# A change to a kernel

A Trainium2 kernel in raw Bass. Each change is traced through the code before it is run; then its result is given, and at the end why.

## The inputs

From the reference program:

~~~python
D_MODEL = 1024
BATCH = 1
SEQ = 1024
DEPTH = 2
D_MIX = D_MODEL
HEAD_DIM = 64
D_M = D_MIX // 4
M_HEADS = D_M // HEAD_DIM
M_CHUNK = 64
D_A = D_MIX // 4
A_HEADS = D_A // HEAD_DIM
IDX_HEADS = 4
IDX_DIM = 64
TOPK_MAX = 256
Q_BLOCK = 128
D_S = D_MIX // 2
S_HEADS = D_S // HEAD_DIM
S_GROUPS = 2
S_STATE = 128
S_CONV = 4
S_CHUNK = 64
CONV_DIM = D_S + 2 * S_GROUPS * S_STATE
ROPE_THETA = 500000.0
ROPE_DIM = HEAD_DIM // 4
D_FF = -(-8 * D_MODEL // (3 * 256)) * 256
EPS = 1e-6
N_IN = (4 * D_M + 2 * M_HEADS) + (3 * D_A + IDX_HEADS * IDX_DIM + IDX_DIM + IDX_HEADS) + (D_S + CONV_DIM + S_HEADS)
kernel_name = "hymba_style_mlstm_dsa_ssd_hybrid"
_drawn_inputs = setup_inputs
def setup_inputs(seed: int = 0) -> dict:
    key = jax.random.key(seed)
    ks = jax.random.split(key, 18)
    f32 = jnp.float32
    nrm = lambda k, shape, s: jax.random.normal(k, shape, f32) * s
    x = jax.random.normal(ks[0], (BATCH, SEQ, D_MODEL), f32)
    positions = jnp.broadcast_to(jnp.arange(SEQ, dtype=jnp.int32), (BATCH, SEQ))
    norm_w = 1.0 + nrm(ks[1], (DEPTH, 4, D_MODEL), 0.02)
    w_in = nrm(ks[2], (DEPTH, D_MODEL, N_IN), D_MODEL ** -0.5)
    i_bias = nrm(ks[3], (DEPTH, M_HEADS), 0.1)
    f_bias = jax.random.uniform(ks[4], (DEPTH, M_HEADS), f32, 3.0, 6.0)
    mlstm_gate_bias = jnp.concatenate([i_bias, f_bias], axis=-1)
    mlstm_norm_w = 1.0 + nrm(ks[5], (DEPTH, D_M), 0.02)
    conv_w = nrm(ks[6], (DEPTH, S_CONV, CONV_DIM), S_CONV ** -0.5)
    conv_b = nrm(ks[7], (DEPTH, CONV_DIM), 0.02)
    dt0 = jnp.exp(jax.random.uniform(ks[8], (DEPTH, S_HEADS), f32, math.log(1e-3), math.log(1e-1)))
    dt_bias = dt0 + jnp.log(-jnp.expm1(-dt0))
    a_log = jnp.log(jax.random.uniform(ks[9], (DEPTH, S_HEADS), f32, 1.0, 16.0))
    d_skip = 1.0 + nrm(ks[10], (DEPTH, S_HEADS), 0.1)
    ssd_norm_w = 1.0 + nrm(ks[11], (DEPTH, D_S), 0.02)
    w_out = nrm(ks[12], (DEPTH, D_MIX, D_MODEL), D_MIX ** -0.5)
    w_gate = nrm(ks[13], (DEPTH, D_MODEL, D_FF), D_MODEL ** -0.5)
    w_up = nrm(ks[14], (DEPTH, D_MODEL, D_FF), D_MODEL ** -0.5)
    w_down = nrm(ks[15], (DEPTH, D_FF, D_MODEL), D_FF ** -0.5)
    return {"x": x, "positions": positions, "norm_w": norm_w, "w_in": w_in,
            "mlstm_gate_bias": mlstm_gate_bias, "mlstm_norm_w": mlstm_norm_w,
            "conv_w": conv_w, "conv_b": conv_b, "dt_bias": dt_bias, "a_log": a_log,
            "d_skip": d_skip, "ssd_norm_w": ssd_norm_w, "w_out": w_out,
            "w_gate": w_gate, "w_up": w_up, "w_down": w_down}
def setup_inputs(seed=0):
    import zlib
    import numpy as np
    out = dict(_drawn_inputs(seed))
    spreads = {}
    factors = {}
    for name, (base, spread) in spreads.items():
        noise = np.random.default_rng([zlib.crc32(name.encode()), seed]).standard_normal(out[name].shape)
        drawn = base * np.exp(spread * noise) if base else spread * noise
        out[name] = __import__('jax').numpy.asarray(drawn.astype(out[name].dtype))
    for name, factor in factors.items():
        out[name] = (out[name] * factor).astype(out[name].dtype)
    return out
~~~

## The kernel

This version passes the check below. Parts that the changes do not touch are left out, as marked.

~~~python
from contextlib import ExitStack
import numpy as np
import concourse.bass as bass
from concourse import mybir
F32 = mybir.dt.float32
F32R = mybir.dt.float32r
F16 = mybir.dt.float16
BF16 = mybir.dt.bfloat16
U8 = mybir.dt.uint8
I32 = mybir.dt.int32
ACT = mybir.ActivationFunctionType
ALU = mybir.AluOpType
AX = mybir.AxisListType
P = 128
D = 1024
S = 1024
DEPTH = 2
KT = D // P
NT = S // P
# ... lines 20 to 61 left out
        self.sem, self.per_layer = sem, per_layer
# ... lines 63 to 87 left out
def build(nc, x, positions, norm_w, w_in, gate_b, m_norm_w, conv_w, conv_b, dt_bias, a_log, d_skip, s_norm_w,
# ... lines 89 to 91 left out
    xmid = nc.dram_tensor("xmid_scratch", [S, D], F32).ap()
    ctx = ExitStack()
    with ctx:
# ... lines 95 to 97 left out
        def sig(name, per_layer):
            if name not in signals:
                signals[name] = Signal(ctx.enter_context(nc.semaphore(name)), per_layer)
            return signals[name]
# ... lines 102 to 104 left out
        raw = [sb(f"raw{s}", [P, D]) for s in range(2)]
        over = ExitStack()
        wo_over = [sb(f"wo_raw{k}", [P, D], F32, over) for k in (0, 4, 1, 5)]
        over.close()
        whi = [sb(f"whi{s}", [P, D], F32R) for s in range(2)]
        wlo = [sb(f"wlo{s}", [P, D], F32R) for s in range(2)]
        cst = sb("cst", [P, N_CONST])
        ident = cst[:, K_ID:K_ID + P]
        nrow = [sb(f"nrow{s}", [P, D]) for s in range(2)]
# ... lines 114 to 136 left out
        tap = [ab(f"tap{k}", [P, S]) for k in range(4)]
        score = ab("score", [P, sum(width)])
        smr = ab("smr", [P, S])
        stage = [ab(f"stage{s}", [P, 3 + S]) for s in range(2)]
        ik = ab("ik", [P, S])
# ... lines 142 to 163 left out
        xw = bb("xw", [P, SH, HD])
        wk = bb("wk", [P, MH, HD])
        y = [bb(f"y{k}", [P, SH, HD]) for k in range(2)]
        nd = [bb(f"nd{k}", [P, MH, HD + 1]) for k in range(2)]
        hsq = bb("hsq", [P, MH, HD])
        catr = bb("catr", [P, 768])
        catf = bb("catf", [P, 2, P])
        cmem = bb("cmem", [P, 2, 2, HD + 1])
        smem = bb("smem", [P, SH, HD])
        wohi = {k: bb(f"wohi{k}", [P, D], F32R) for k in (2, 3)}
        wolo = {k: bb(f"wolo{k}", [P, D], F32R) for k in (2, 3)}
        wo_raw6 = bb("wo_raw6", [P, D])
        b_mem.close()
        mix_mem.close()
        d_mem = ExitStack()
        def db(name, shape, dt=F32):
            return sb(name, shape, dt, d_mem)
        mixn = [db(f"mixn{s}", [P, D]) for s in range(2)]
        db("over_gates", [P, 624])
        for k in (0, 1, 4, 5):
            wohi[k] = db(f"wohi{k}", [P, D], F32R)
            wolo[k] = db(f"wolo{k}", [P, D], F32R)
            db(f"over_chunk{k}", [P, NW * P - 2 * D])
        for k in (6, 7):
            wohi[k] = db(f"wohi{k}", [P, D], F32R)
            wolo[k] = db(f"wolo{k}", [P, D], F32R)
        xres = [db(f"xres{s}", [P, D]) for s in range(2)]
        d_mem.close()
        e_mem = ExitStack()
        def eb(name, shape, dt=F32):
            return sb(name, shape, dt, e_mem)
        yacc = eb("yacc", [P, NT, D])
        hhi = [eb(f"hhi{s}", [P, 2, S], F32R) for s in range(2)]
        hlo = [eb(f"hlo{s}", [P, 2, S], F32R) for s in range(2)]
        late = ExitStack()
        late_resid = [sb(f"resid{t}", [P, D], F32, late) for t in (NT - 2, NT - 1)]
        late.close()
        dhi = [eb(f"dhi{s}", [P, D], F32R) for s in range(2)]
        dlo = [eb(f"dlo{s}", [P, D], F32R) for s in range(2)]
        sg = eb("sg", [P, S])
        hf = eb("hf", [P, S])
        own = [eb(f"resid{t}", [P, D]) for t in range(NT - 3)]
        e_mem.close()
        const_in = sig("const_in", 0)
        rot_step = sig("rot_step", 0)
        rot_act = sig("rot_act", 0)
        ident_in = sig("ident_in", 0)
        cs_in = sig("cs_in", 32)
        cleared = sig("cleared", 4)
        n1_in = sig("n1_in", 16)
# ... lines 214 to 220 stand in the diff
        raw_in = [sig("raw_in0", 16 * 47), sig("raw_in1", 16 * 49)]
        w_hi = sig("w_hi", N_UNITS)
        w_lo = sig("w_lo", N_UNITS)
        pj = sig("pj", 4 * FB)
        half_pj = sig("half_pj", 2 * N_PROJ)
        half_ev = sig("half_ev", 2 * N_PROJ)
        spilled = [sig(f"spilled{s}", 16 * 10) for s in range(2)]
        aux_names = [("norm", t) for t in range(NT)] + ["iw", "cw", ("rope", 0), "cum", ("rope", 1), "gbrow", ("rope", 2), "arow"]
        for _m, _n, _after in ((0, 10, ("rope", 3)), (10, 10, ("rope", 4)), (20, 12, ("av", 0))):
            aux_names += [("idx", _m + _i) for _i in range(_n)] + [_after]
        aux_names += ["mcol", ("av", 1), ("rope", 5), ("rope", 6)]
        aux_at = {name: i for i, name in enumerate(aux_names)}
        n_aux = len(aux_names)
        aux_full = [sig(f"aux_full{s}", (n_aux + 1 - s) // 2) for s in range(2)]
        aux_free = [sig(f"aux_free{s}", (n_aux + 1 - s) // 2) for s in range(2)]
        rows_v = sig("rows_v", 12)
        rows_a = sig("rows_a", 5)
        act_fin = sig("act_fin", 2)
        rope_v = sig("rope_v", 3 * 3)
        rope_p = sig("rope_p", 3 * 4)
        acc = sig("acc", NT * AH)
        masked = sig("masked", NT)
        selected = sig("selected", NT - 2)
        taps = sig("taps", 4 * 8)
        y_add = sig("y_add", 2 + NT * FB)
        e_x = sig("e_x", NT)
        e_out = [sig(f"e_out{s}", 16 * NT // 2) for s in range(2)]
        conv = sig("conv", 3 * 8)
        csilu = sig("csilu", 8)
        def aux(name):
            i = aux_at[name]
            s = i % 2
            return s, i // 2, ps[:, 2 + 2 * s:4 + 2 * s, :].rearrange("p a b -> p (a b)")
        def raw_wait(u):
            return 16 * (u // 2) if u % 2 == 0 else 16 * ((u + 1) // 2 + 1)
        def unit_psum(u):
            return ps[:, 2 * (u % 2):2 * (u % 2) + 2, :].rearrange("p a b -> p (a b)")
        def tiles(ap):
            return ap.rearrange("p (k n) -> p k n", n=P)
        w_in_v = w_in.rearrange("l (k p) n -> l p k n", p=P)
        rate = small[:, 8:16]
        row = lambda l, a: a[bass.ds(l, 1)]
        def load_unit(sp, L, u):
            dst = tiles(raw[u % 2][:, :])
            if u == U_IK:
                for j in range(2):
                    sp.dma_start(dst[:, :, HD * j:HD * (j + 1)], row(L, w_in_v)[0, :, :, C_IK:C_IK + HD]).then_inc(raw_in[u % 2].sem, 16)
            else:
                c0 = UNIT_COL[u]
                sp.dma_start(dst, row(L, w_in_v)[0, :, :, c0:c0 + P]).then_inc(raw_in[u % 2].sem, 16)
# ... lines 271 to 306 left out
        def norm_stat(act, L, t, src, junk, s):
            act.activation(junk, src, ACT.Square, accum_out=small[:, s:s + 1]).then_inc(a_stat.sem, 1)
            act.wait_ge(*a_stat(L, 3 * t + 1))
            act.activation(small[:, s + 1:s + 2], small[:, s:s + 1], ACT.Ln, bias=EPS, scale=1.0 / D).then_inc(a_stat.sem, 1)
            act.wait_ge(*a_stat(L, 3 * t + 2))
            act.activation(small[:, s + 2:s + 3], small[:, s + 1:s + 2], ACT.Exp, scale=-0.5).then_inc(a_stat.sem, 1)
        def norm_hi(act, L, t):
            s, n, bank = aux(("norm", t))
            act.wait_ge(*aux_full[s](L, n + 1))
            act.activation(act_hi[:, :, t * P:(t + 1) * P], tiles(bank), ACT.Copy).then_inc(a_hi.sem, 1)
        def normalise(v, L, t, dst, src, s):
            v.wait_ge(*a_stat(L, 3 * t + 3))
            v.scalar_tensor_tensor(out=dst, in0=src, scalar=small[:, s + 2:s + 3], in1=nrow[1][:, :],
                                   op0=ALU.mult, op1=ALU.mult).then_inc(a_xn.sem, 1)
        def norm_lo(v, L, t):
            s, n, bank = aux(("norm", t))
# ... lines 323 to 325 left out
        def layer(L):
            def copied(name):
                s, n, _ = aux(name)
                return aux_free[s](L, n + 1)
            def projected(u, half=1):
                return half_pj(L, u + 2 * half + 1 if u < 2 else 2 * u + half + 1)
            def evicted(u, half=1):
                return half_ev(L, u + 2 * half + 1 if u < 2 else 2 * u + half + 1)
            rope_tiles = [(U_IK, ik[:, :]), (U_IQ, iq[:, 0]), (U_IQ + 1, iq[:, 1]), (U_AK, ak[:, 0]), (U_AK + 1, ak[:, 1]),
                          (U_AQ, aq[:, 0]), (U_AQ + 1, aq[:, 1])]
            rope_of = {u: i for i, (u, _) in enumerate(rope_tiles)}
            dec_row = small[0:MH, 16:24]
            work = ties[:, :].bitcast(F32)
            gpre = work[:, 0:192].rearrange("p (c q r) -> p c q r", q=3, r=8)
            gexp, gone, glog = [work[:, 192 + 128 * i:320 + 128 * i].rearrange("p (c q r) -> p c q r", q=2, r=8) for i in range(3)]
            csrc = work[:, 576:672].rearrange("p (c r) -> p c r", r=12)
            gsrc = work[:, 672:960].rearrange("p (c r) -> p c r", r=36)
            mpl = work[0:MH, 960:976]
            start_row = aq[0:MH, 1, :]
            idx_of = lambda e: range(4 * (e // 3) + 2 * (e % 3) - 2, 4 * (e // 3) + 2 * (e % 3)) if e % 3 else range(0)
            heads = lambda a, n: a.rearrange("p (h n) -> p h n", n=n)
            lg, pt, oatt = [iq[:, 0], iq[:, 1]], [ik[:, :], smw[:, :, :].rearrange("p k n -> p (k n)")], [cosf[:, 0:AH * HD], cosf[:, AH * HD:2 * AH * HD]]
            mx, nb, sm_, rs = 32, 36, 40, 48
            N_PAIRS = NT * AH
            pair23 = ps[:, 2:4, :].rearrange("p a b -> p (a b)")
            by_token = spill.rearrange("j p t -> p j t")
            early_in = sig("early_in", 32)
            chunk_in = [sig(f"chunk_in{s}", 16 * len(range(s, NT, PLACES))) for s in range(PLACES)]
            c_clear = sig("c_clear", 4)
            c_qk = sig("c_qk", N_PAIRS)
            c_max = sig("c_max", N_PAIRS)
            c_bias = sig("c_bias", N_PAIRS)
            c_exp = sig("c_exp", N_PAIRS)
            c_turn = sig("c_turn", N_PAIRS)
            c_pt = sig("c_pt", N_PAIRS)
            c_pv = sig("c_pv", N_PAIRS)
            c_out = sig("c_out", 2 * NT)
            c_cat = sig("c_cat", NT)
            c_hi = sig("c_hi", NT)
            c_lo = sig("c_lo", NT - KEPT)
            c_kept = sig("c_kept", KEPT)
            dots = lambda m: pair23 if m >= 4 * AH else ps[:, 2 + m % 2, :]
            kept = lambda c: tiles(score[:, sbase[c]:sbase[c] + 2 * P] if c else sinf[:, HALF:HALF + 2 * P])
            x_in = out if L else x
            def cos_sin(engine):
                if L:
                    engine.wait_ge(*cs_in(L, 32))
                else:
                    engine.wait_ge(rot_act.sem, 2)
# ... lines 375 to 396 stand in the diff
                    parameters(sp, L)
                sp.dma_start(cwr[0:4, :], row(L, conv_w)[0]).then_inc(par_in.sem, 16)
                sp.dma_start(cwr[4:5, :], row(L, conv_b)).then_inc(par_in.sem, 16)
                sp.dma_start(cwr[5:8, :], row(L, conv_w)[0, 0:3]).then_inc(par_in.sem, 16)
                if L:
                    sp.dma_start(cosf[:, :], rot[0]).then_inc(cs_in.sem, 16)
                    sp.dma_start(sinf[:, :], rot[1]).then_inc(cs_in.sem, 16)
                for u in range(3, N_PROJ):
                    sp.wait_ge(*w_lo(L, u - 1))
                    load_unit(sp, L, u)
                    if L == 0 and u == U_AQ:
                        sp.wait_ge(rot_act.sem, 2)
                        sp.wait_ge(rot_step.sem, 9)
                        sp.dma_start(rot[0], cosf[:, :]).then_inc(cs_in.sem, 16)
                        sp.dma_start(rot[1], sinf[:, :]).then_inc(cs_in.sem, 16)
                        sp.wait_ge(*cs_in(L, 32))
                    if u == U_MO:
                        sp.wait_ge(*csilu(L, 8))
                        for s in range(2):
                            sp.wait_ge(*spilled[s](L, 16 * 4))
                        sp.dma_start(wc[0][:, 0:W_Z, :], by_token[:, 0:W_Z, 0:P]).then_inc(early_in.sem, 16)
                for s in range(2):
                    sp.wait_ge(*spilled[s](L, 16 * 9))
                sp.dma_start(wc[0][:, W_Z:W_MV, :], by_token[:, W_Z:W_MV, 0:P]).then_inc(early_in.sem, 16)
                for s in range(2):
                    sp.wait_ge(*spilled[s](L, 16 * 10))
                sp.dma_start(wc[0][:, W_MV:NW, :], by_token[:, W_MV:NW, 0:P]).then_inc(chunk_in[0].sem, 16)
            def a_gpsimd(pool):
                if L == 0:
                    clear_small(pool)
                pool.memset(stage[0][:, 0:3], 0.0).then_inc(cleared.sem, 1)
                pool.memset(stage[1][:, 0:3], 0.0).then_inc(cleared.sem, 1)
                def lo(u):
                    pool.wait_ge(*w_hi(L, u + 1))
                    pool.tensor_tensor(wlo[u % 2][:, :], raw[u % 2][:, :], whi[u % 2][:, :].bitcast(F32), ALU.subtract)\
                        .then_inc(w_lo.sem, 1)
                def rotate(i):
                    u, dst = rope_tiles[i]
                    n = 3 * (i - 3)
                    pool.wait_ge(*evicted(u))
                    if i == 3:
                        cos_sin(pool)
                    pool.tensor_tensor(dst, stage[u % 2][:, 3:], cosf[:, :], ALU.mult).then_inc(rope_p.sem, 1)
                    pool.wait_ge(*copied(("rope", i)))
                    pool.tensor_tensor(tap[3][:, :], tap[3][:, :], sinf[:, :], ALU.mult).then_inc(rope_p.sem, 1)
                    pool.wait_ge(*rope_p(L, n + 2))
                    pool.tensor_tensor(dst, dst, tap[3][:, :], ALU.add).then_inc(rope_p.sem, 1)
                def conv_sum(j):
                    pool.wait_ge(*taps(L, 4 * j + 2))
                    pool.tensor_tensor(tap[0][:, :], tap[0][:, :], tap[1][:, :], ALU.add).then_inc(conv.sem, 1)
                    pool.wait_ge(*taps(L, 4 * j + 4))
                    pool.tensor_tensor(tap[2][:, :], tap[2][:, :], tap[3][:, :], ALU.add).then_inc(conv.sem, 1)
                    pool.wait_ge(*conv(L, 3 * j + 2))
                    pool.tensor_tensor(tap[0][:, :], tap[0][:, :], tap[2][:, :], ALU.add).then_inc(conv.sem, 1)
# ... lines 451 to 464 left out
            def a_scalar(act):
# ... lines 466 to 469 left out
                def evac(u, half):
# ... lines 471 to 476 left out
                    if half == 0:
                        if v in rope_of:
                            i = rope_of[v]
                            act.wait_ge(*(rope_v(L, 3 * i + 3) if i < 3 else rope_p(L, 3 * (i - 3) + 3)))
                        elif v in (U_AV, U_AV + 1):
                            s, n, _ = aux(("av", v - U_AV))
                            act.wait_ge(*aux_full[s](L, n + 1))
                        elif v >= U_XBC:
                            act.wait_ge(*spilled[v % 2](L, 16 * ((v - U_XBC) // 2 + 1)))
                    f = ACT.Copy
                    k = 1.0
                    if U_SZ <= u < U_SZ + 4:
                        f = ACT.Silu
                    if U_MO <= u < U_MO + 2:
                        f = ACT.Sigmoid
                    if U_MK <= u < U_MK + 2:
                        k = HD ** -0.5
                    act.wait_ge(*projected(u, half))
                    act.activation(stage[u % 2][:, 3 + half * HALF:3 + (half + 1) * HALF], ps[:, half, :], f, scale=k)\
                       .then_inc(half_ev.sem, 1)
                def rope_copy(i):
                    s, n, bank = aux(("rope", i))
                    act.wait_ge(*aux_full[s](L, n + 1))
                    if i >= 1:
                        act.wait_ge(*(rope_v(L, 3 * i) if i <= 3 else rope_p(L, 3 * (i - 3))))
                    act.activation(tap[3][:, :], bank, ACT.Copy).then_inc(aux_free[s].sem, 1)
                def columns(name, dst, src):
                    s, n, bank = aux(name)
                    act.wait_ge(*aux_full[s](L, n + 1))
                    act.activation(dst, src(bank), ACT.Copy).then_inc(aux_free[s].sem, 1)
                def spill_unit(u):
                    j = u - U_XBC
                    act.dma_start(spill[j], stage[u % 2][:, 3:]).then_inc(spilled[u % 2].sem, 16)
                def conv_silu(u):
                    act.wait_ge(*conv(L, 3 * (u - U_XBC) + 3))
                    act.activation(stage[u % 2][:, 3:], tap[0][:, :], ACT.Silu).then_inc(csilu.sem, 1)
                    act.wait_ge(*csilu(L, u - U_XBC + 1))
                    spill_unit(u)
                def conv_taps(u):
                    act.wait_ge(*evicted(u))
                    if u == U_XBC:
                        act.wait_ge(*copied("cw"))
                        act.wait_ge(*cleared(L, 4))
                        act.wait_ge(*rope_p(L, 12))
                        act.wait_ge(*acc(L, NT * AH))
                    for k in range(4):
                        act.activation(tap[k][:, :], stage[u % 2][:, k:k + S], ACT.Identity,
                                       bias=convc[:, u - U_XBC, 4:5] if k == 3 else 0.0,
                                       scale=convc[:, u - U_XBC, k:k + 1]).then_inc(taps.sem, 1)
                if L == 0:
# ... lines 527 to 536 stand in the diff
                            first_hi(act, L, t // 2 - 2)
                def whole(u):
                    evac(u, 0)
                    evac(u, 1)
                    if u + 2 < N_PROJ:
                        hi(u + 2)
                def relu(m):
                    s, n, bank = aux(("idx", m))
                    w = width[m // AH]
                    act.wait_ge(*aux_full[s](L, n + 1))
                    if m >= 2:
                        act.wait_ge(*acc(L, m - 1))
                    act.activation(tap[m % 2][:, 0:w], bank[:, 0:w], ACT.Relu).then_inc(aux_free[s].sem, 1)
                def extras(v):
                    if v in rope_of and v > U_IQ + 1:
                        rope_copy(rope_of[v])
                    if v in (U_AV, U_AV + 1):
                        columns(("av", v - U_AV), avr[:, :, P * (v - U_AV):P * (v - U_AV + 1)], tiles)
                def exps(m):
                    c, h = divmod(m, AH)
                    act.wait_ge(*c_bias(L, m + 1))
                    if h == 0 and c >= 2:
                        act.wait_ge(*c_out(L, 2 * (c - 2) + 1))
                    act.activation(lg[m % 2][:, 0:width[c]], lg[m % 2][:, 0:width[c]], ACT.Exp,
                                   bias=small[:, nb + m % 2:nb + m % 2 + 1], scale=HD ** -0.5,
                                   accum_out=small[:, sm_ + AH * (c % 2) + h:sm_ + AH * (c % 2) + h + 1]).then_inc(c_exp.sem, 1)
                def turned_out(m):
                    act.wait_ge(*c_turn(L, m + 1))
                    if m >= 2:
                        act.wait_ge(*c_pv(L, m - 1))
                    act.activation(pt[m % 2][:, 0:width[m // AH]],
                                   ps[:, 4:6, :].rearrange("p a b -> p (a b)")[:, 0:width[m // AH]],
                                   ACT.Copy).then_inc(c_pt.sem, 1)
                def hi_rows(c):
                    act.wait_ge(*c_cat(L, c + 1))
                    dst = kept(c) if c < KEPT else act_hi[:, 2:4, c * P:(c + 1) * P]
                    act.activation(dst, tiles(ps[:, 6 + c % 2, 256:512]), ACT.Copy).then_inc(c_hi.sem, 1)
                def kept_hi(c):
                    act.wait_ge(*projected(N_PROJ - 1))
                    act.wait_ge(*c_hi(L, c + 1))
                    act.activation(act_hi[:, 2:4, c * P:(c + 1) * P], kept(c), ACT.Copy).then_inc(c_kept.sem, 1)
                def gate_columns():
                    s, n, bank = aux("iw")
                    act.wait_ge(*aux_full[s](L, n + 1))
                    act.activation(iwc[:, :, :], tiles(bank)[:, :, R_IW:R_IW + AH], ACT.Copy)
                    act.activation(gpre, bank.rearrange("p (c q r) -> p c q r", q=4, r=32)[:, :, 0:3, 0:8], ACT.Copy)\
                       .then_inc(aux_free[s].sem, 1)
                def gate_logs():
                    act.wait_ge(*rows_v(L, 1))
                    act.activation(gexp, gexp, ACT.Exp).then_inc(rows_a.sem, 1)
                    act.wait_ge(*rows_v(L, 2))
                    act.activation(glog, gone, ACT.Ln).then_inc(rows_a.sem, 1)
                def gate_rows():
                    s, n, bank = aux("arow")
                    act.wait_ge(*aux_full[s](L, n + 1))
# ... lines 592 to 596 left out
                def gate_decays():
                    s, n, bank = aux("mcol")
# ... lines 599 to 686 left out
            def a_tensor(pe):
# ... lines 688 to 707 left out
                def take(name):
                    s, n, bank = aux(name)
                    if n >= 1:
                        pe.wait_ge(*aux_free[s](L, n))
                    return s, bank
                def swap_halves(i):
                    u, _ = rope_tiles[i]
                    s, bank = take(("rope", i))
                    pe.wait_ge(*evicted(u))
                    for half in range(2):
                        mm = pe.matmul(ps[:, 2 + 2 * s + half, :], cst[:, K_ROT:K_ROT + P],
                                       stage[u % 2][:, 3 + half * HALF:3 + (half + 1) * HALF], start=True, stop=True)
                    mm.then_inc(aux_full[s].sem, 1)
                def turn(name, src):
                    s, bank = take(name)
                    for j in range(NT):
                        mm = pe.transpose(tiles(bank)[:, j], src[:, j * P:(j + 1) * P], ident)
                    mm.then_inc(aux_full[s].sem, 1)
                def cumulate():
                    s, bank = take("cum")
                    pe.wait_ge(*rows_v(L, 6))
                    pe.matmul(bank[:, 0:96], cst[:, K_TRI:K_TRI + P], csrc.rearrange("p c r -> p (c r)"), start=True, stop=True)\
                      .then_inc(aux_full[s].sem, 1)
                def gate_rows(name, src, w):
                    s, bank = take(name)
                    pe.wait_ge(*rows_v(L, 8))
                    for c in range(NT):
                        mm = pe.matmul(bank[0:w, c * P:(c + 1) * P], src[:, c], ident, start=True, stop=True)
                    mm.then_inc(aux_full[s].sem, 1)
                def gate_columns():
                    s, bank = take("mcol")
                    pe.wait_ge(*rows_a(L, 4))
                    pe.wait_ge(*copied("arow"))
                    for c in range(NT):
                        pe.matmul(bank[:, MH * c:MH * (c + 1)], mrow[0:MH, c * P:(c + 1) * P], ident[0:MH, 0:MH], start=True, stop=True)
                    for h in range(MH):
                        pe.matmul(bank[:, 32 + 16 * h:48 + 16 * h], cst[0:MH, K_SEL + P * h:K_SEL + P * (h + 1)], mpl,
                                  start=True, stop=True)
                    for h in range(SH):
                        pe.matmul(bank[:, 96 + 8 * h:104 + 8 * h], cst[0:SH, K_SEL + P * h:K_SEL + P * (h + 1)],
                                  arow[0:SH, P - 1::P], start=True, stop=True)
                    for p in range(2):
                        mm = pe.matmul(bank[:, 160 + 8 * p:168 + 8 * p], cst[0:MH, K_PAIR + P * p:K_PAIR + P * (p + 1)], dec_row,
                                       start=True, stop=True)
                    mm.then_inc(aux_full[s].sem, 1)
                def conv_columns():
                    s, bank = take("cw")
                    pe.wait_ge(*par_in(L, 16 * 7))
                    for j in range(KT):
                        mm = pe.matmul(bank[:, 8 * j:8 * j + 8], cwr[0:8, j * P:(j + 1) * P], ident[0:8, 0:8], start=True, stop=True)
                    mm.then_inc(aux_full[s].sem, 1)
                if L == 0:
# ... lines 760 to 766 stand in the diff
                    quarter(0, 0)
                    quarter(0, 1)
                    normed(6)
                    normed(7)
                    quarter(1, 0)
                    quarter(1, 1)
                else:
                    pe.wait_ge(*y_add(L - 1, 2 + NT * FB - 1))
                    pe.wait_ge(*copied(("norm", 2)))
                    pe.wait_ge(*copied(("norm", 3)))
                    quarter(0, 0)
                    normed(5)
                    quarter(0, 1)
                    normed(6)
                    quarter(1, 0)
                    normed(7)
                    quarter(1, 1)
                pe.wait_ge(*copied(("norm", NT - 1)))
                pe.wait_ge(*copied(("norm", NT - 2)))
                for u in range(2):
                    quarter(u, 2)
                    quarter(u, 3)
                pe.wait_ge(*evicted(0))
                turn("iw", smr[:, :])
                conv_columns()
                project(2)
                swap_halves(0)
                cumulate()
                project(3)
                swap_halves(1)
                gate_rows("gbrow", gsrc, 36)
                def index_pair(m):
                    c, h = divmod(m, AH)
                    two = [take(("idx", m + i)) for i in range(2)]
                    for b0 in range(0, width[c], HALF):
                        b1 = min(b0 + HALF, width[c])
                        for i, (s, bank) in enumerate(two):
                            mm = pe.matmul(bank[:, b0:b1], iq[HD * i:HD * (i + 1), h // 2, c * P:(c + 1) * P],
                                           ik[HD * i:HD * (i + 1), b0:b1], start=True, stop=True)
                            if b1 == width[c]:
                                mm.then_inc(aux_full[s].sem, 1)
                def extras(v):
                    if v in rope_of and v > U_IQ + 1:
                        swap_halves(rope_of[v])
                    if v in (U_AV, U_AV + 1):
                        pe.wait_ge(*evicted(v))
                        turn(("av", v - U_AV), stage[v % 2][:, 3:])
                def logits(m):
                    c, h = divmod(m, AH)
# ... lines 816 to 863 left out
                gate_rows("arow", scol[:, :, 0, :], SH)
                quarter(4, 2)
                quarter(4, 3)
                pe.wait_ge(*rope_v(L, 9))
                for u in range(5, 8):
                    for e in range(8):
                        eighth(u, e)
                        for m in idx_of(8 * (u - 5) + e)[::2]:
                            index_pair(m)
                    extras(u - 1)
                gate_columns()
                for u in range(8, U_EARLY):
                    project(u)
                    extras(u - 1)
                for u in range(U_EARLY, U_EARLY + EARLY // 2):
                    attend(2 * (u - U_EARLY))
                    quarter(u, 0)
                    attend(2 * (u - U_EARLY) + 1)
                    quarter(u, 1)
                    quarter(u, 2)
                    quarter(u, 3)
                for u in range(U_EARLY + EARLY // 2, U_LATE):
                    project(u)
                for u in range(U_LATE, N_PROJ):
                    for e in range(8):
                        eighth(u, e)
                        attend(EARLY + 8 * (u - U_LATE) + e)
                for k in range(N_PAIRS, N_PAIRS + 4):
                    attend(k)
                cat_turn(NT - 1)
            def a_vector(v):
                def angles():
                    v.wait_ge(const_in.sem, 32)
                    v.tensor_copy(ang, smr[:, :].bitcast(I32)).then_inc(rot_step.sem, 1)
                    v.wait_ge(rot_step.sem, 1)
                    v.tensor_scalar(ang, ang, cst[:, K_FRQ:K_FRQ + 1], None, ALU.mult).then_inc(rot_step.sem, 1)
                    v.wait_ge(rot_step.sem, 2)
                    v.tensor_scalar(turns, ang, float(1 / (2 * np.pi)), 12582912.0, ALU.mult, ALU.add).then_inc(rot_step.sem, 1)
                    v.wait_ge(rot_step.sem, 3)
                    v.tensor_scalar(turns, turns, 12582912.0, None, ALU.subtract).then_inc(rot_step.sem, 1)
                    for i, part in enumerate(TWO_PI_PARTS):
                        v.wait_ge(rot_step.sem, 4 + i)
                        v.scalar_tensor_tensor(out=ang, in0=turns, scalar=-part, in1=ang,
                                               op0=ALU.mult, op1=ALU.add).then_inc(rot_step.sem, 1)
                    v.wait_ge(rot_step.sem, 7)
                    v.tensor_scalar(ang, ang, 3.1415925, -3.1415925, ALU.min, ALU.max).then_inc(rot_step.sem, 1)
                    v.tensor_copy(below[:, :], cst[:, K_NEG:K_NEG + P])
                    v.tensor_copy(unit_b[:, :], ident)
                    v.tensor_scalar(minus_b[:, :], ident, -1.0, None, ALU.mult)
                if L == 0:
# ... lines 914 to 920 stand in the diff
                    v.wait_ge(rot_act.sem, 3)
                    v.tensor_scalar(cosf[:, :], half_sin, -2.0, 1.0, ALU.mult, ALU.add).then_inc(rot_step.sem, 1)
                cos_sin(v)
                v.wait_ge(*par_in(L, 16 * 7))
                step = [0]
                def then(ins):
                    ins.then_inc(rows_v.sem, 1)
                    step[0] += 1
                    v.wait_ge(*rows_v(L, step[0]))
                def rope_first(i):
                    u, dst = rope_tiles[i]
                    v.wait_ge(*evicted(u))
                    v.tensor_tensor(dst, stage[u % 2][:, 3:], cosf[:, :], ALU.mult).then_inc(rope_v.sem, 1)
                def rope_rest(i):
                    u, dst = rope_tiles[i]
                    v.wait_ge(*copied(("rope", i)))
                    v.tensor_tensor(tap[3][:, :], tap[3][:, :], sinf[:, :], ALU.mult).then_inc(rope_v.sem, 1)
                    v.wait_ge(*rope_v(L, 3 * i + 2))
                    v.tensor_tensor(dst, dst, tap[3][:, :], ALU.add).then_inc(rope_v.sem, 1)
                def gate_logs():
                    pre = gpre[:, :, 1:3, :]
                    v.memset(start_row, 0.0)
                    v.memset(mpl[:, 0:1], 0.0)
                    v.memset(gsrc, 0.0)
                    v.wait_ge(*copied("iw"))
                    then(v.scalar_tensor_tensor(out=gexp, in0=pre, scalar=-1.0, in1=pre, op0=ALU.mult, op1=ALU.min))
                    v.wait_ge(*rows_a(L, 2))
                    then(v.tensor_scalar(gone, gexp, 1.0, None, ALU.add))
                    v.wait_ge(*rows_a(L, 3))
                    then(v.scalar_tensor_tensor(out=gone, in0=gone, scalar=1.0, in1=gexp, op0=ALU.subtract, op1=ALU.subtract))
                    then(v.tensor_tensor(glog, glog, gone, ALU.subtract))
                    v.scalar_tensor_tensor(out=csrc[:, :, 0:MH], in0=gpre[:, :, 1, 0:MH], scalar=0.0, in1=glog[:, :, 0, 0:MH],
                                           op0=ALU.min, op1=ALU.subtract)
                    then(v.scalar_tensor_tensor(out=scol[:, :, 3, :], in0=gpre[:, :, 2, :], scalar=0.0, in1=glog[:, :, 1, :],
                                                op0=ALU.max, op1=ALU.add))
                    then(v.scalar_tensor_tensor(out=csrc[:, :, MH:MH + SH], in0=scol[:, :, 3, :], scalar=-1.0,
                                                in1=rate.rearrange("p (o h) -> p o h", o=1).broadcast_to([P, NT, SH]),
                                                op0=ALU.mult, op1=ALU.mult))
                def gate_sums():
                    s, n, bank = aux("cum")
                    cum = bank[:, 0:96].rearrange("p (c r) -> p c r", r=12)
                    v.wait_ge(*aux_full[s](L, n + 1))
                    v.tensor_copy(gsrc[:, :, 32:32 + MH], cum[:, :, 0:MH])
                    then(v.tensor_tensor(gcol[:, :, 0, :], gpre[:, :, 0, 0:MH], cum[:, :, 0:MH], ALU.subtract))
                    v.tensor_copy(scol[:, :, 0, :], cum[:, :, MH:MH + SH]).then_inc(aux_free[s].sem, 1)
                    then(v.tensor_copy(gsrc[:, :, 0:MH], gcol[:, :, 0, :]))
                def gate_maxima():
                    s, n, bank = aux("gbrow")
                    v.wait_ge(*aux_full[s](L, n + 1))
                    then(v.tensor_copy(start_row[:, P::P], bank[32:32 + MH, P - 1:S - P:P]))
# ... lines 971 to 975 left out
                def gate_decays():
                    s, n, bank = aux("mcol")
                    v.wait_ge(*aux_full[s](L, n + 1))
# ... lines 979 to 1001 left out
                for m in range(NT * AH):
                    c, h = divmod(m, AH)
                    sc = score[:, sbase[c]:sbase[c] + width[c]]
                    v.wait_ge(*copied(("idx", m)))
                    src = tap[m % 2][:, 0:width[c]]
# ... lines 1007 to 1013 left out
                for c in range(NT):
                    diag = score[:, sbase[c] + c * P:sbase[c] + width[c]]
# ... lines 1016 to 1018 left out
                for c in range(2):
                    n = score[:, sbase[c]:sbase[c] + width[c]]
# ... lines 1021 to 1024 left out
                def maximum(m):
# ... lines 1026 to 1032 left out
                    v.tensor_tensor_reduce(lg[m % 2][:, 0:width[c]], dots(m)[:, 0:width[c]],
                                           score[:, sbase[c]:sbase[c] + width[c]], 1.0, -3.4e38, ALU.add, ALU.max,
# ... lines 1035 to 1060 left out
                of = lambda c: score[:, sbase[c]:sbase[c] + width[c]]
# ... lines 1062 to 1197 left out
            def stats(act, done, at_count, src, junk, s):
                act.activation(junk, src, ACT.Square, accum_out=small[:, s:s + 1]).then_inc(done.sem, 1)
                act.wait_ge(*done(L, at_count + 1))
                act.activation(small[:, s + 1:s + 2], small[:, s:s + 1], ACT.Ln, bias=EPS, scale=1.0 / D).then_inc(done.sem, 1)
# ... lines 1202 to 1210 left out
            def b_sync(sp):
# ... lines 1212 to 1219 left out
                def x_tile(t):
                    if t >= 2:
                        sp.wait_ge(*x_out[t % 2](L, 16 * (t // 2)))
                        sp.wait_ge(*d_xn(L, t - 1))
                    sp.dma_start(xres[t % 2][:, :], x_in[t * P:(t + 1) * P, :]).then_inc(xr_in[t % 2].sem, 16)
# ... lines 1225 to 1239 left out
                sp.dma_start(nrow[0][:, :], row(L, norm_w)[:, 1].broadcast_to([P, D])).then_inc(d_par.sem, 16)
                sp.dma_start(nrow[1][:, :], row(L, norm_w)[:, 2].broadcast_to([P, D])).then_inc(d_par.sem, 16)
                sp.wait_ge(*s_upd(L, NT))
                sp.wait_ge(*s_y(L, NT))
                x_tile(0)
                x_tile(1)
# ... lines 1246 to 1249 left out
                for t in range(NT):
                    sp.wait_ge(*d_x(L, t + 1))
                    sp.dma_start(xmid[t * P:(t + 1) * P, :], xres[t % 2][:, :]).then_inc(x_out[t % 2].sem, 16)
                    if t + 2 < NT:
                        x_tile(t + 2)
# ... lines 1255 to 1701 left out
            def e_sync(sp):
# ... lines 1703 to 1716 left out
                sp.dma_start(nrow[0][:, :], row(L, norm_w)[:, 3].broadcast_to([P, D])).then_inc(e_par.sem, 16)
                if N < DEPTH:
                    sp.wait_ge(*d_xn(L, NT))
                    sp.dma_start(nrow[1][:, :], row(N, norm_w)[:, 0].broadcast_to([P, D])).then_inc(n1_in.sem, 16)
# ... lines 1721 to 1743 left out
            def e_gpsimd(pool):
# ... lines 1745 to 1769 left out
                for i in range(2):
                    pool.memset(yacc[:, 4 * i:4 * i + 4], 0.0).then_inc(y_add.sem, 1)
# ... lines 1772 to 1779 left out
                for t in range(NT):
                    pool.wait_ge(*e_yn(L, t + 1))
                    pool.wait_ge(*e_in[t % 2](L, 16 * (NT // 2)))
                    pool.tensor_tensor(resid[t], resid[t], yacc[:, t], ALU.add).then_inc(e_x.sem, 1)
                    if N < DEPTH and t in (5, 6):
                        first_lo(pool, N, t - 5)
            def e_scalar(act):
# ... lines 1787 to 1830 left out
                def stat_y(t):
# ... lines 1832 to 1834 left out
                    stats(act, e_stat, 3 * t, yacc[:, t], sg[:, :], STAT_Y + 3 * (t % 4))
                def stat_x(t):
# ... lines 1837 to 1839 left out
                    norm_stat(act, N, t, resid[t], sg[:, :], STAT_X + 3 * (t % 4))
# ... lines 1841 to 1852 left out
            def e_tensor(pe):
# ... lines 1854 to 1869 left out
                def down(b, p, u, dh, dl, place, turning=False):
                    def turn_next(t):
                        s, n, bank = aux(("norm", t))
# ... lines 1873 to 1875 left out
                        for j in range(NT):
                            mm = pe.transpose(tiles(bank)[:, j], yacc[:, t, j * P:(j + 1) * P], ident)
                        mm.then_inc(aux_full[s].sem, 1)
# ... lines 1879 to 1911 left out
            def e_vector(v):
# ... lines 1913 to 1918 left out
                def add_tile(b, t):
# ... lines 1920 to 1923 left out
                    v.tensor_tensor(yacc[:, t], yacc[:, t], place(t), ALU.add).then_inc(y_add.sem, 1)
# ... lines 1925 to 1936 left out
                for step in range(NT + 3):
# ... lines 1938 to 1940 left out
                    if 0 <= t < NT:
                        s = STAT_Y + 3 * (t % 4)
                        v.wait_ge(*e_stat(L, 3 * t + 3))
                        v.scalar_tensor_tensor(out=yacc[:, t], in0=yacc[:, t], scalar=small[:, s + 2:s + 3],
                                               in1=nrow[0][:, :], op0=ALU.mult, op1=ALU.mult).then_inc(e_yn.sem, 1)
                    t = step - 2
                    if N < DEPTH and 0 <= t < NT:
                        normalise(v, N, t, yacc[:, t], resid[t], STAT_X + 3 * (t % 4))
# ... lines 1949 to 1975 left out
        for L in range(DEPTH):
# ... lines 1977 to 1980 left out
def kernel(**inputs):
# ... lines 1982 to 1986 left out
    host["x"] = host["x"].reshape(S, D)
# ... lines 1988 to 1991 left out
    out = nc.dram_tensor("out", (S, D), F32, kind="ExternalOutput").ap()
    build(nc, *args, out)
    r = _run(nc, [arrays], core_ids=[0])
    return r.results[0]["out"].reshape(1, S, D)
~~~

## The check

Each version is built for the chip and then run in the instruction-level simulator with its race detector on. The run must end, and the outputs must be finite and agree with the reference within bounds. A version can fail by a data race, a semaphore race, a deadlock, NaN or inf, wrong values, a read of memory that it has not written, or a refusal by the build. The simulator fills memory that was never written with NaN and refuses most reads of bytes that still belong to an earlier tile.

## Change 1, to the kernel above

~~~diff
--- before.py
+++ after.py
@@ -214,7 +214,7 @@
         bcol_in = sig("bcol_in", 16 * 3)
         par_in = sig("par_in", 16 * 7)
         sm_in = sig("sm_in", 16 * 4)
-        xa_in = [sig(f"xa_in{s}", 16 * 2) for s in range(4)]
+        xa_in = [sig(f"xa_in{t}", 0) for t in range(NT)]
         a_stat = sig("a_stat", 3 * NT)
         a_xn = sig("a_xn", NT)
         a_hi = sig("a_hi", NT)
@@ -375,22 +375,20 @@
                     engine.wait_ge(rot_step.sem, 9)
             ang, turns, half_sin = aq[:, 0], aq[:, 1], ak[:, 0]
             N_STAT = 48
+            def x_place(t):
+                return tap[t][:, :] if t < 4 else score[:, (t - 4) * D:(t - 3) * D]
             def a_sync(sp):
                 def x_tile(t):
-                    if t >= 4:
-                        sp.wait_ge(*aux_full[aux(("norm", t - 4))[0]](L, aux(("norm", t - 4))[1] + 1))
-                    sp.dma_start(tap[t % 4][:, :], x_in[t * P:(t + 1) * P, :]).then_inc(xa_in[t % 4].sem, 16)
+                    sp.dma_start(x_place(t), x_in[t * P:(t + 1) * P, :]).then_inc(xa_in[t].sem, 16)
                 if L == 0:
                     sp.dma_start(cst[:, 0:P], table[:, 0:P]).then_inc(ident_in.sem, 16)
                     x_tile(0)
                     x_tile(1)
                     sp.dma_start(nrow[1][:, :], row(L, norm_w)[:, 0].broadcast_to([P, D])).then_inc(n1_in.sem, 16)
-                    x_tile(2)
-                    x_tile(3)
+                    for t in range(2, NT):
+                        x_tile(t)
                     small_weights(sp, L)
                     load_unit(sp, L, 1)
-                    for t in range(4, NT):
-                        x_tile(t)
                     sp.dma_start(cst[:, P:], table[:, P:]).then_inc(const_in.sem, 16)
                     sp.dma_start(smr[:, :].bitcast(I32), positions.broadcast_to([P, S])).then_inc(const_in.sem, 16)
                     load_unit(sp, L, 2)
@@ -527,10 +525,10 @@
                     act.preload_act_table_set("natural_log_exp_and_others")
                     for t in range(NT + 2):
                         if t < NT:
-                            act.wait_ge(*xa_in[t % 4](L, 16 * (t // 4 + 1)))
+                            act.wait_ge(*xa_in[t](L, 16))
                             if t >= 4:
                                 act.wait_ge(*a_xn(L, t - 3))
-                            norm_stat(act, L, t, tap[t % 4][:, :], ik[:, :], N_STAT + 3 * (t % 4))
+                            norm_stat(act, L, t, x_place(t), ik[:, :], N_STAT + 3 * (t % 4))
                         if t >= 2:
                             norm_hi(act, L, t - 2)
                         if t in (4, 6):
@@ -760,7 +758,7 @@
                     pe.wait_ge(ident_in.sem, 16)
                 def normed(t):
                     pe.wait_ge(*a_xn(L, t + 1))
-                    turn(("norm", t), yacc[:, t] if L else tap[t % 4][:, :])
+                    turn(("norm", t), yacc[:, t] if L else x_place(t))
                 if L == 0:
                     for t in range(6):
                         normed(t)
@@ -914,7 +912,7 @@
                     v.wait_ge(*n1_in(L, 16))
                     for t in range(NT + 2):
                         if t < NT:
-                            normalise(v, L, t, tap[t % 4][:, :], tap[t % 4][:, :], N_STAT + 3 * (t % 4))
+                            normalise(v, L, t, x_place(t), x_place(t), N_STAT + 3 * (t % 4))
                         if t >= 2:
                             norm_lo(v, L, t - 2)
                     angles()
~~~

### Trace

1. The diff, hunk by hunk.
   - Signals: `xa_in` goes from four semaphores (32 per layer) to `NT` = 8 semaphores with per-layer step 0.
   - `x_place(t)`: `tap[t]` for t = 0..3, `score[:, (t-4)*D:(t-3)*D]` for t = 4..7.
   - `a_sync`: `x_tile` loses its `aux_full` wait, writes `x_place(t)` and increments `xa_in[t]`. Tiles 2..7 are all issued before `small_weights` and `load_unit(1)`.
   - `a_scalar`: waits `xa_in[t](L, 16)` and squares `x_place(t)`.
   - `a_tensor`: at L = 0 `normed(t)` transposes `x_place(t)`.
   - `a_vector`: `normalise` reads and writes `x_place(t)`.

2. Bounds of `score`, `[P, sum(width)]`. Tile 7 takes columns 3072..4095. The tail `score[:, sbase[c] + c*P : sbase[c] + width[c]]` is used as the diagonal, so `width[c]` exceeds `c*P`. The matmul loop in `index_pair` reads keys up to `width[c]` at most 1024. With 128-column steps the sum is at least 128*(1+...+8) = 4608, which is above 4096. The views are in bounds. `ab("score", ...)` passes no dtype, as `tap` and `raw` do not, so it has the same default type as `tap`. Each place is 1024 contiguous columns on 128 partitions, the same shape as `tap[t]`.

3. Semaphore counts. Is a per-layer step of 0 wrong for layer 1? The only printed increments are in `x_tile`, called under `if L == 0`, and the only wait is inside the L == 0 branch of `a_scalar`. Each of the eight gets exactly one DMA, +16, and is waited at 16. The Trainium skill (DMA: Bandwidth & Descriptors) says only the full 16 means that all data landed, and that two DMAs in flight on one semaphore can fill each other's count. Here no two DMAs share one, so an intermediate count cannot mislead. `const_in` likewise has step 0 with layer-0 increments. Four more semaphores are added; the printed names lie below the 256 on the core, of which some are reserved, although the complete list is not printed.

4. The removed wait on tile t >= 4. It protected `tap[t % 4]` from being overwritten while PE still transposed tile t-4. Now tile 4 goes to score 0..1023, tile 5 to 1024..2047, and tile 7 to 3072..4095. No two x tiles share bytes, so the WAR that the wait guarded no longer exists.

5. First trip, t = 0. SP writes `tap[0]`, `xa_in[0]` = 16. ACT squares `tap[0]` into junk `ik`, then Ln and Exp bring `a_stat` to 3. DVE waits `a_stat(L, 3)` and normalises in place. Its write follows ACT's Square, because each `a_stat` wait in `norm_stat` chains on the previous completion. PE waits `a_xn` >= 1 and transposes.

6. Middle trip, t = 4. ACT waits `xa_in[4]` = 16 and `a_xn(L, 1)`, so slot `N_STAT + 0` was consumed by tile 0's normalise. It squares score 0..1023. DVE waits `a_stat` 15 and rewrites score 0..1023. PE waits `a_xn` 5 and turns that same view. DVE never waits on the DMA directly, but `a_stat` 15 follows ACT's wait, so the arrival is transitively ordered.

7. Last trip, t = 7. ACT needs `xa_in[7]` = 16 and `a_xn` >= 4, DVE needs `a_stat` 24, and PE's `normed(7)` needs `a_xn` 8. The statistic slot `N_STAT + 9` was tile 3's, freed by `a_xn` 4. All three engines name the same view through one helper, so no tile is read from an old place.

8. Does any later writer of `score` overtake PE's read? The first printed index step on DVE waits `copied(("idx", m))`, raised by ACT's `relu` after PE's `aux_full` of `index_pair(m)`. PE issues `index_pair` from u = 5 on, after `normed(7)`. The Trainium skill (TensorE) states that matmuls start and complete in program order, and a transpose is one. Hence all reads of `score` as x end before any idx signal. DVE's own writes from normalise are also older, since PE had waited for `a_xn` 8. This closes for m = 0 and for every later m.

9. Does any later writer of `tap` overtake? `rope_copy(0)` writes `tap[3]` after `aux_full` of rope 0, which PE posts in `swap_halves(0)`, after all `normed` calls. `relu` writes `tap[0]`/`tap[1]` after an idx signal, and the conv taps come later still. The old tiles 4..7 had the same bytes read at the same PE points, so tiles 0..3 finish earlier.

10. What else was ordered by SP's removed stalls? `cst[:, P:]`, the positions into `smr`, and `load_unit(2)` into `raw[0]` can now start before the first transposes. In the first transposes PE reads only `cst[:, 0:P]` of `cst`, as `ident`, disjoint from `P:`. `smr` is first read by `angles` behind `const_in` 32. `load_unit(2)` is the first printed load into `raw[0]`: `raw_wait(0)` is 0, and unit 2 waits 16, so unit 0 does not come through it. The bodies of `small_weights`, `clear_small` and `parameters` are left out. `small_weights` still precedes these loads on SP, so any wait it holds on the clearing still runs first.

11. Could a DMA now land in memory still used? At L = 0 nothing printed touches `score` or `tap` before the x tiles. `ang`, `turns`, `half_sin` are in `aq` and `ak`, and the junk is `ik`. Whether a hidden allocation such as `cwr` is a view of `score` cannot be told; the printed lines show none.

12. Could the new order deadlock? `x_tile` now waits for nothing, so SP reaches `small_weights` unconditionally. Every wait on the x path is met by SP's issue or by the same ACT/DVE/PE chain. Removing waits adds no cycle, and moving `small_weights` behind unblocked DMAs adds none.

13. Second layer. `normed` uses `yacc` there. The x DMAs do not recur, and `score` is not borrowed again, so layer-0 chunk use and the later phases' overlays are unaffected.

14. Forecast. The riskiest new access is DVE's index accumulation into `score` against PE's transpose of tiles 4..7. It is closed by `v.wait_ge(*copied(("idx", m)))` together with PE's program order. Nothing followed reached a failure; the residual risk lies in unprinted allocations. The version should pass.

Verdict before the run: it passes the check (chance of passing: 91 in 100).

### Result

The version passed the check. It also gave the right result on a Trainium2 chip.

## Why change 1 passed

A near version failed with a semaphore race:

~~~text
SemaphoreRace: Activation (I-307) waits for semaphore $110 xa_in0 >= 16, which can be met by SP (I-53) (incremented it to 16) and also by SP (I-58) (incremented it to 32): on hardware the wait may pass after either.
~~~

From that version to this one:

~~~diff
--- before.py
+++ after.py
@@ -215,5 +215,5 @@
         par_in = sig("par_in", 16 * 7)
         sm_in = sig("sm_in", 16 * 4)
-        xa_in = [sig(f"xa_in{s}", 16 * 2) for s in range(4)]
+        xa_in = [sig(f"xa_in{t}", 0) for t in range(NT)]
         a_stat = sig("a_stat", 3 * NT)
         a_xn = sig("a_xn", NT)
@@ -380,5 +380,5 @@
             def a_sync(sp):
                 def x_tile(t):
-                    sp.dma_start(x_place(t), x_in[t * P:(t + 1) * P, :]).then_inc(xa_in[t % 4].sem, 16)
+                    sp.dma_start(x_place(t), x_in[t * P:(t + 1) * P, :]).then_inc(xa_in[t].sem, 16)
                 if L == 0:
                     sp.dma_start(cst[:, 0:P], table[:, 0:P]).then_inc(ident_in.sem, 16)
@@ -526,5 +526,5 @@
                     for t in range(NT + 2):
                         if t < NT:
-                            act.wait_ge(*xa_in[t % 4](L, 16 * (t // 4 + 1)))
+                            act.wait_ge(*xa_in[t](L, 16))
                             if t >= 4:
                                 act.wait_ge(*a_xn(L, t - 3))
~~~

The easiest place to break was the arrival count of the x tiles. The change drops SP's `aux_full` wait before tiles 4 to 7, so tiles t and t+4 can be in flight together. The near version kept `xa_in[t % 4]`. There tiles 0 and 4 both add 16 to `xa_in0`, and nothing holds the second back, so Activation's wait for 16 can be met by either DMA. The message says this: SP (I-53) takes it to 16 and SP (I-58) to 32. That these are tiles 0 and 4 is likely; the message does not name the tiles.

In this version `xa_in = [sig(f"xa_in{t}", 0) for t in range(NT)]` gives each tile its own semaphore, with one increment of 16 and one wait for 16. In the kernel before the change, sharing was safe because tile t+4 was issued only after `aux_full` of tile t, which follows ACT's statistics, DVE's `a_xn` and PE's transpose.

The deciding rule comes from the message, and the Trainium skill's DMA page agrees: two DMAs in flight on one semaphore can fill each other's count.

The dropped wait also guarded the bytes. `x_place` replaces it with eight disjoint places, and `v.wait_ge(*copied(("idx", m)))`, with PE's program order, keeps the later scores off them.

The trace in hindsight. The forecast was right. Step 3 decided it: one DMA, one increment of 16 and one wait per semaphore, which is the very point where the near version failed. Steps 4 and 8 closed the byte hazards. Steps 10 to 12 rested partly on left-out lines: the bodies of `small_weights`, `clear_small` and `parameters`, and unprinted allocations over `score` or `tap`. The pass settles those doubts for the simulator, including the deadlock question of step 12. On the chip, the result was right in the run reported.

To carry over. When a change removes the wait that kept two DMAs on one semaphore apart, check that each increment a wait on that semaphore does not count is ordered after the wait or after the increments it counts (a semaphore per DMA is one way), that each DMA that can now be in flight has its own bytes, and that the first later writer of those bytes waits behind their last reader.
